# A change to a kernel

A Trainium2 kernel in raw Bass. Each change is traced through the code before it is run; then its result is given, and at the end why.

## The inputs

From the reference program:

~~~python
D_MODEL = 1024
BATCH = 1
SEQ = 512
DEPTH = 2
CHUNK = 64
NORM_EPS = 1e-6
L2_EPS = 1e-6
D_FF = 2816
MACARON_WEIGHT = 0.5
DN_HEADS = 4
DN_HEAD_DIM = 128
DN_WIDTH = DN_HEADS * DN_HEAD_DIM
CONV_K = 4
SWA_Q_HEADS = 8
SWA_KV_HEADS = 2
SWA_GROUP = SWA_Q_HEADS // SWA_KV_HEADS
SWA_HEAD_DIM = 64
SWA_Q_WIDTH = SWA_Q_HEADS * SWA_HEAD_DIM
SWA_KV_WIDTH = SWA_KV_HEADS * SWA_HEAD_DIM
SWA_WINDOW = 128
WINDOW_CHUNKS = SWA_WINDOW // CHUNK
ROPE_THETA = 10000.0
MIX_SPLIT_SIZES = (DN_WIDTH, DN_WIDTH, DN_WIDTH, DN_WIDTH, DN_HEADS, DN_HEADS,
                   SWA_Q_WIDTH, SWA_KV_WIDTH, SWA_KV_WIDTH, D_MODEL, D_MODEL)
MIX_IN_WIDTH = sum(MIX_SPLIT_SIZES)
kernel_name = "hybrid_gdn_swa_macaron_block"
_drawn_inputs = setup_inputs
def setup_inputs(seed: int = 0) -> dict:
    key = jax.random.key(seed)
    ks = jax.random.split(key, 24)
    f32 = jnp.float32
    def dense(k, fan_in, fan_out):
        return jax.random.normal(k, (DEPTH, fan_in, fan_out), f32) * fan_in ** -0.5
    def gain(k, n):
        return 1.0 + 0.02 * jax.random.normal(k, (DEPTH, n), f32)
    dt = jnp.exp(jax.random.uniform(ks[10], (DEPTH, DN_HEADS), f32, math.log(1e-3), math.log(1e-1)))
    return {
        "x": jax.random.normal(ks[0], (BATCH, SEQ, D_MODEL), f32),
        "ffn1_pre_norm": gain(ks[1], D_MODEL),
        "ffn1_w_in": dense(ks[2], D_MODEL, 2 * D_FF),
        "ffn1_w_out": dense(ks[3], D_FF, D_MODEL),
        "ffn1_post_norm": gain(ks[4], D_MODEL),
        "mix_pre_norm": gain(ks[5], D_MODEL),
        "mix_w_in": dense(ks[6], D_MODEL, MIX_IN_WIDTH),
        "dn_conv_w": jax.random.normal(ks[7], (DEPTH, CONV_K, 3 * DN_WIDTH), f32) * CONV_K ** -0.5,
        "dn_a_log": jnp.log(jax.random.uniform(ks[8], (DEPTH, DN_HEADS), f32, 1.0, 16.0)),
        "dn_dt_bias": dt + jnp.log(-jnp.expm1(-dt)),
        "dn_out_norm": gain(ks[9], DN_HEAD_DIM),
        "swa_sinks": jax.random.normal(ks[11], (DEPTH, SWA_Q_HEADS), f32),
        "w_branch_a": dense(ks[12], DN_WIDTH, D_MODEL),
        "w_branch_b": dense(ks[13], SWA_Q_WIDTH, D_MODEL),
        "mix_w_out": dense(ks[14], D_MODEL, D_MODEL),
        "mix_post_norm": gain(ks[15], D_MODEL),
        "ffn2_pre_norm": gain(ks[16], D_MODEL),
        "ffn2_w_in": dense(ks[17], D_MODEL, 2 * D_FF),
        "ffn2_w_out": dense(ks[18], D_FF, D_MODEL),
        "ffn2_post_norm": gain(ks[19], D_MODEL),
    }
def setup_inputs(seed=0):
    import zlib
    import numpy as np
    out = dict(_drawn_inputs(seed))
    spreads = {}
    factors = {'ffn1_post_norm': 2.955,
     'dn_out_norm': 8.839,
     'swa_sinks': 8.0,
     'ffn2_pre_norm': 4.145,
     'ffn2_post_norm': 16.281,
     'mix_post_norm': 3.0}
    for name, (base, spread) in spreads.items():
        noise = np.random.default_rng([zlib.crc32(name.encode()), seed]).standard_normal(out[name].shape)
        drawn = base * np.exp(spread * noise) if base else spread * noise
        out[name] = jnp.asarray(drawn.astype(out[name].dtype))
    for name, factor in factors.items():
        out[name] = (out[name] * factor).astype(out[name].dtype)
    return out
~~~

## The kernel

This version passes the check below. Parts that the changes do not touch are left out, as marked.

~~~python
import concourse.bass as bass
from concourse import mybir
from contextlib import ExitStack
DEPTH, SEQ, D, FF = 2, 512, 1024, 2816
P = 128
KT = D // P
FT = FF // P
TT = SEQ // P
CH = 64
NCH = SEQ // CH
H = 4
EPS = 1e-6
DK_SCALE = float(P) ** -0.5
SWA_SCALE = float(CH) ** -0.5
RING = 4
RAWS = 2
A_CHUNKS = (FT // 2) * (KT // 2)
B_CHUNKS = 24
M_CHUNKS = 56
LAYER_CHUNKS = 2 * (A_CHUNKS + B_CHUNKS) + M_CHUNKS
CHUNK_A = (0, A_CHUNKS + B_CHUNKS + M_CHUNKS)
CHUNK_M = A_CHUNKS + B_CHUNKS
M_UNITS = 36 * 4 + 4 * 2 + 16 * 4
LAYER_UNITS = 2 * 4 * (A_CHUNKS + B_CHUNKS) + M_UNITS
UNIT_A = (0, 4 * (A_CHUNKS + B_CHUNKS) + M_UNITS)
UNIT_M = 4 * (A_CHUNKS + B_CHUNKS)
M_TILES = 38 + 16 + 8
FFN_TILES = 2 * FT + KT
LAYER_TILES = 2 * FFN_TILES + M_TILES
TILE_A = (0, FFN_TILES + M_TILES)
TILE_M = FFN_TILES
HALVES = range(16, 20)
def ends(L, n):
    return L == DEPTH - 1 and n == 2
def out_ks(i):
    return (i,) if i < 2 else (2 * i - 2, 2 * i - 1)
def m_unit(j):
    return UNIT_M + (4 * j if j < 16 else 64 + 2 * (j - 16) if j < 20 else 72 + 4 * (j - 20))
G_PRE, G_POST = (0, 16), (8, 24)
G_MIXPRE, G_MIXPOST = 32, 40
C_CONV = 48
C_ONORM = 96
C_ALOG, C_DT, C_SINK = 97, 101, 105
C_BA = 109
NPAR = C_BA + 64
K_ID, K_ONE, K_TRI, K_STRICT, K_ROT = (P * i for i in range(5))
# ... lines 47 to 49 left out
K_LEV = K_I8 + 8
LEVELS = (4, 5)
TOP = LEVELS[-1]
K_UP, K_BLK = K_LEV + 64 * len(LEVELS), K_LEV + 64 * len(LEVELS) + 64
NCONST = K_BLK + 64
SB = 16
def mix_steps():
    s = {j: [] for j in range(M_CHUNKS)}
    s[3] = [("xnorm",), ("evac", 0), ("evac", 1), ("evac", 2), ("ba",), ("evac", 3), ("conv", 0)]
    s[4] = [("bat",), ("gprep",), ("silu", 0), ("conv", 1)]
    s[5] = [("gsum",), ("conv", 2), ("silu", 1)]
    s[6] = [("conv", 3), ("silu", 2), ("decay", 0), ("decay", 1)]
    s[7] = [("evac", 4), ("evac", 5), ("evac", 6), ("evac", 7), ("silu", 3), ("off", 0), ("off", 1), ("conv", 4)]
    s[8] = [("ktr", 0), ("ktr", 1), ("conv", 5), ("silu", 4)]
    s[9] = [("ktr", 2), ("ktr", 3), ("knorm",), ("conv", 6), ("silu", 5)]
    s[10] = [("conv", 7), ("silu", 6), ("kk", 0), ("kk", 1)]
    s[11] = [("evac", 8), ("evac", 9), ("evac", 10), ("evac", 11), ("silu", 7), ("kk", 2), ("kk", 3), ("conv", 8)]
    s[12] = [("diag",), ("conv", 9), ("silu", 8)]
    s[13] = [("conv", 10), ("silu", 9), ("lst", 0)]
    s[14] = [("conv", 11), ("silu", 10), ("lst", 1), ("solve",)]
    s[15] = [("evac", 12), ("evac", 13), ("evac", 14), ("evac", 15), ("silu", 11), ("lst", 2)]
    s[16] = [("lst", 3), ("lq",), ("rope", 0), ("rope", 1)]
    s[17] = [("rope", 2), ("rope", 3), ("vtr", 0), ("vtr", 1), ("amask",)]
    s[18] = [("qk", 0), ("qk", 1), ("inv1", 0), ("inv1", 1), ("vtr", 2)]
    s[19] = [("evac", 16), ("evac", 17), ("qk", 2), ("qk", 3), ("invp", 0, 4), ("invp", 1, 4), ("vtr", 3), ("rope", 4)]
    s[20] = [("invd", 0, 4), ("invd", 1, 4), ("vwin", 0), ("vwin", 1)]
    s[21] = [("invp", 0, 5), ("invp", 1, 5)]
    s[22] = [("invd", 0, 5), ("invd", 1, 5), ("sc", 0)]
    s[23] = [("evac", i) for i in range(18, 22)] + [("zcp",), ("vx", 0), ("vx", 1)]
    s[24] = [("zx", 0), ("zx", 1)]
    s[25] = [("wt", 0), ("wt", 1)]
    s[26] = [("wt", 2), ("wt", 3)]
    for n in range(NCH):
        if n:
            s[22 + n].append(("sc", n))
        s[23 + n].append(("pt", n))
        s[24 + n].append(("pv", n))
    for t in range(TT):
        s[25 + 3 * t].append(("sv", t))
        s[26 + 3 * t].append(("so", t))
        s[27 + 3 * t].append(("on", t))
        s[28 + 3 * t].append(("otr", t))
    for i in range(4):
        s[24 + i].append(("zsilu", i))
    for g in range(4):
        s[27 + 4 * g] = [("evac", 22 + 4 * g + i) for i in range(4)] + s[27 + 4 * g]
    s[37] += [("ybs", 0), ("ybs", 1)]
    s[38] += [("ybs", 2), ("ybs", 3)]
    s[40] += [("yas", 0)]
    s[41] += [("evac", 38 + i) for i in range(4)] + [("yas", 1)]
    s[42] += [("yas", 2)]
    for b, j in enumerate((43, 45, 47)):
# ... lines 102 to 104 left out
MIX_STEPS = mix_steps()
# ... lines 106 to 140 left out
def count_uses():
    seen, use = {b: 0 for b in (2, 3, 4, 5, 6, 7)}, {}
    for j in range(M_CHUNKS):
        for step in MIX_STEPS[j]:
            for b in banks_of(step):
                use[step, b] = seen[b]
                seen[b] += 1
    for h in range(1, 4):
        use[("lst", h), 5] = use[("lst", 0), 5]
    return use, seen
USE, USES = count_uses()
def block_cols(v, lev, odd):
    s = 1 << lev
    names = " ".join("pabcd"[:len(v.shape) - 1])
    w = v.rearrange(f"{names} (n o s) -> {names} n o s", o=2, s=s)
    return w[:, :, odd, :] if len(v.shape) == 2 else w[:, :, :, odd, :]
def half_cols(v, lev):
    return v.rearrange("p (c n s) -> p c n s", c=8, s=1 << lev)
class Signal:
    def __init__(self, handle, per, grant=0):
        self.h, self.per, self.grant = handle, per, grant
    def at(self, layer, n):
        return layer * self.per + (n + self.grant)
def trunk(nc, wstream, xT, par, consts, rope, out):
    f32, f32r = mybir.dt.float32, mybir.dt.float32r
    ALU, ACT, AX = mybir.AluOpType, mybir.ActivationFunctionType, mybir.AxisListType
    ctx = ExitStack()
    with ctx:
        kb = 1024
        base = -(-nc.sbuf_base // 32) * 32
        top = nc.sbuf_usable_end
        def at(name, shape, off, dt=f32):
            return nc.alloc_sbuf_tensor_at(name, shape, dt, offset=base + int(off))
        X_AT, HHI_AT, HLO_AT = 0, 16 * kb, 60 * kb
# ... lines 175 to 184 left out
        free = [198 * kb]
        def small(name, cols, dt=f32):
            off = free[0]
            free[0] += -(-cols // 8) * 32
            return at(name, [P, cols], off, dt)
# ... lines 190 to 202 left out
        mx, mneg, sm, es, rden = (small(n, 8) for n in ("mx", "mneg", "sm", "es", "rden"))
# ... lines 204 to 211 left out
        Z = at("Z", [P, 16, CH], 48 * kb)
        S = at("S", [P, H, P], 48 * kb)
# ... lines 214 to 222 left out
        NN = at("NN", [P, 16, P], 60 * kb)
        o = at("o", [P, TT, H, P], 60 * kb)
        Zt = at("Zt", [P, 16, CH], 68 * kb)
        kte = at("kte", [P, TT, H, P], 72 * kb)
        cv = at("cv", [P, 4, 516], 80 * kb)
        sq = at("sq", [P, NCH, 4, CH], 80 * kb)
        sk = at("sk", [P, SEQ], 88.5 * kb)
        vwin = at("vwin", [P, NCH, P], 90.5 * kb)
        sv = at("sv", [P, SEQ], 94.5 * kb)
        pexp = at("pexp", [P, 4, P], 94.5 * kb)
        pT = at("pT", [P, 4, P], 96.5 * kb)
        skz = at("skz", [P, 2, SEQ], 98.5 * kb)
        rcs = at("rcs", [P, 2, SEQ], 144 * kb)
        Cs01 = at("Cs01", [P, 16, CH], 148 * kb)
        z = at("z", [P, H, SEQ], 144 * kb)
        gates = at("gates", [P, 16, SEQ], 72 * kb)
# ... lines 239 to 243 left out
        ps = ctx.enter_context(nc.psum_tensor("ps", [P, 8 * SEQ], f32))
        def bank(b, lo=0, n=SEQ, p0=0, p1=P):
            return ps[p0:p1, b * SEQ + lo:b * SEQ + lo + n]
        x_home = nc.dram_tensor("x_home", [P, KT, SEQ], f32).ap()
        dg_home = nc.dram_tensor("dg_home", [8, 16, SB, SB], f32).ap()
        sol_home = nc.dram_tensor("sol_home", [8, 16, SB, SB], f32).ap()
        def sem(name, per, grant=0):
            return Signal(ctx.enter_context(nc.semaphore(name)), per, grant)
# ... lines 252 to 278 left out
        pool_link = sem("pool_link", POOL_LINKS)
        pe_begun, pool_begun = sem("pe_begun", 0), sem("pool_begun", 0)
        misc = {b: sem(f"misc{b}", USES[b]) for b in USES}
# ... lines 282 to 323 left out
        p_norm = sem("p_norm", 8)
# ... lines 325 to 339 left out
        ident, ones = con[:, K_ID:K_ID + P], con[:, K_ONE:K_ONE + P]
        i64 = con[:, K_I64:K_I64 + 64]
        def chunks(v):
            return v.rearrange("p (n c) -> p n c", c=CH)
        def attn_in(i):
            return sq[:, :, i, :] if i < 4 else chunks(sk[:, :])
        def many(v, n):
            return v.rearrange("p (a c) -> p a c", a=1).to_broadcast([P, n, 64])
        def pc(layer, col, n=1):
            return prm[:, bass.ds(layer * NPAR + col, n)]
        ROW = {"x0": 0, "y0": 1, "x1": 2, "y1": 3, "x2": 4, "y2": 5}
        block = ctx.enter_context(nc.Block())
        @block.sync
        def _(sp):
# ... lines 354 to 360 left out
            sp.dma_start(raw[:, 0, :], wstream[2]).then_inc(raw_ready[2].h, 16)
            def load(L, c, cols=1024, s=0):
                s = (s + 3) % RING
                sp.wait_ge(split_done.h, split_done.at(L, c + 3 - RAWS + 1))
                sp.dma_start(raw[:, s % RAWS, 0:cols], wstream[L * LAYER_CHUNKS + (c + 3)][:, 0:cols]).then_inc(raw_ready[s].h, 16)
            def ffn(L, f):
                with sp.Fori(0, FT // 2) as it:
                    for s in range(4):
                        load(L, it * 4 + (CHUNK_A[f] + s), s=s)
                for i in range(B_CHUNKS):
                    load(L, CHUNK_A[f] + A_CHUNKS + i, 512 if i + 3 in (12, 13) else 1024, s=i % RING)
# ... lines 372 to 395 left out
        def _(pe):
            pe.sem_inc(gemm_done.h, 16)
            def mm3(o, s, w, bhi, blo, first, last):
                lh, ll = whi[:, s, w * P:(w + 1) * P], wlo[:, s, w * P:(w + 1) * P]
                pe.matmul(o, lh, bhi, start=first, stop=False)
                pe.matmul(o, lh, blo, start=False, stop=False)
                return pe.matmul(o, ll, bhi, start=False, stop=last)
            def first_chunk(L, c, s, outs, u0, bank_free):
                pe.wait_ge(split_done.h, split_done.at(L, c + 1))
                for i in range(2):
                    pe.wait_ge(u_lo.h, u_lo.at(L, u0 + 2 * s + i + 1))
                    for m, o in enumerate(outs):
                        if s == 0 and i == 0:
                            pe.wait_ge(tile_read.h, tile_read.at(L, bank_free + m + 1))
                        k = 2 * s + i
                        last = mm3(o, s, i * len(outs) + m, uhi[:, k, :], ulo[:, k, :], k == 0, k == KT - 1)
                        if i:
                            last.then_inc(gemm_done.h, 1)
            def chunk(L, c, s, outs, ks, bhi, blo, k0, kn, before=None):
                pe.wait_ge(split_done.h, split_done.at(L, c + 1))
                for m, o in enumerate(outs):
                    if before is not None:
                        before(m)
                    for i, k in enumerate(ks):
                        last = mm3(o, s, i * len(outs) + m, bhi[:, k, :], blo[:, k, :], k == k0, k == kn - 1)
                    last.then_inc(gemm_done.h, 1)
            def stat(acc, o):
                for t in range(TT):
                    last = pe.matmul(o[:, t:t + 1], acc[:, t * P:(t + 1) * P], ones[:, 0:1], start=True, stop=True)
                return last
            def row(r, o):
                for t in range(TT):
                    last = pe.matmul(o[:, t * P:(t + 1) * P], r[:, t:t + 1].to_broadcast([P, P]), ident, start=True, stop=True)
                return last
            def x_stat(L, n):
                pe.wait_ge(con_in.h, 16)
                pe.wait_ge(x_added.h, x_added.at(L, 7 * n))
                stat(tmp[:, 5, :], bank(7)).then_inc(stat_done.h, 1)
            def x_row(L, n):
                pe.wait_ge(rc_done.h, rc_done.at(L, ROW[f"x{n}"] + 1))
                row(rcx, bank(7)).then_inc(row_done.h, 1)
            def y_norm(L, n):
                pe.wait_ge(y_added.h, y_added.at(L, 7 * n + 7))
                pe.wait_ge(y7_out.h, y7_out.at(L, n + 1))
                stat(tmp[:, 2, :], bank(7)).then_inc(stat_done.h, 1)
                pe.wait_ge(rc_done.h, rc_done.at(L, ROW[f"y{n}"] + 1))
                row(rc, bank(7)).then_inc(row_done.h, 1)
# ... lines 443 to 445 left out
                        def before(m, s=s):
                            if s == 0:
                                if norm and m == 0:
                                    pe.wait_ge(tile_read.h, tile_read.at(L, TILE_A[f]))
                                    x_stat(L, 2 * f)
                                if norm and m == 2:
                                    x_row(L, 2 * f)
                                if norm and m == 3:
                                    pe.wait_ge(r_ready.h, r_ready.at(L, ROW[f"x{2 * f}"] + 1))
                                elif not (norm and m == 0):
                                    pe.wait_ge(tile_read.h, tile_read.at(L, it * 4 + (TILE_A[f] - 8 + m + 1)))
# ... lines 457 to 470 left out
                        def before(m, i=i, ks=ks):
                            if i == 0:
                                pe.wait_ge(tile_read.h, tile_read.at(L, tb - 8 + 4 * grp + m + 1))
                            if m == 0 and grp == 0:
                                pe.wait_ge(h_lo.h, h_lo.at(L, f * FT + ks[-1] + 1))
                        chunk(L, 12 * grp + (CHUNK_A[f] + A_CHUNKS + i), i % RING, outs, ks, hhi, hlo, 0, FT, before)
                y_norm(L, 2 * f)
            def use(L, step, b):
                pe.wait_ge(misc_out[b].h, misc_out[b].at(L, USE[step, b]))
            def done(ins, b):
                ins.then_inc(misc[b].h, 1)
            def free_of_waits():
                pe.sem_inc(pe_begun.h, 1)
            def mixer(L):
                def got(step, b):
                    pe.wait_ge(misc_out[b].h, misc_out[b].at(L, USE[step, b] + 1))
                def half(v, a, i):
                    return v[CH * a:CH * a + CH, i, :]
                def do(step):
# ... lines 490 to 583 left out
                    elif k in ("ktr", "vtr"):
                        t, b = step[1], banks_of(step)[0]
                        use(L, step, b)
                        pe.wait_ge(silu_done.h, silu_done.at(L, 8 if k == "vtr" else 4))
                        for h in range(H):
                            src = kq[:, 0, h, t * P:(t + 1) * P] if k == "ktr" else vT[:, h, t * P:(t + 1) * P]
# ... lines 590 to 645 left out
                    elif k == "pt":
                        n = step[1]
                        w = P if n else CH
                        use(L, step, 6)
                        pe.wait_ge(p_norm.h, p_norm.at(L, n + 1))
                        free_of_waits()
                        for b4 in range(4):
                            last = pe.transpose(bank(6, b4 * P, P, 0, w), pexp[:, b4, 0:w], ident)
                        done(last, 6)
                    elif k == "pv":
                        n = step[1]
                        w = P if n else CH
                        use(L, step, 7)
                        got(("pt", n), 6)
                        free_of_waits()
                        for gg in range(2):
# ... lines 662 to 716 left out
                        def before(m, j=j, i=i, g0=g0):
                            if i == 0:
                                prev = (g0 + m - 4 if g0 <= 16 else 14 + m if g0 == 18 and m > 1 else 16 + m if g0 == 18 else g0 + m - 4)
                                pe.wait_ge(tile_read.h, tile_read.at(L, TILE_M + prev + 1 if g0 else TILE_M - 8 + m + 1))
                                if g0 == 18 and m > 1:
                                    pe.wait_ge(misc_out[m].h, misc_out[m].at(L, USES[m]))
# ... lines 723 to 726 left out
                        def before(m, grp=grp, i=i):
                            if i == 0:
                                pe.wait_ge(tile_read.h, tile_read.at(L, TILE_M + 38 + 4 * grp + m - 4 + 1))
                            if m == 0 and grp % 2 == 0:
                                pe.wait_ge(ys_lo.h, ys_lo.at(L, 4 * (grp // 2) + 2 * i + 2))
# ... lines 732 to 734 left out
                        def before(m, grp=grp, i=i):
                            if i == 0 and grp == 1:
                                pe.wait_ge(tile_read.h, tile_read.at(L, TILE_M + 50 + m + 1))
                            if i == 0 and grp == 0:
                                pe.wait_ge(misc_out[4 + m].h, misc_out[4 + m].at(L, USES[4 + m]))
                            if m == 0 and grp == 0:
                                pe.wait_ge(mg_lo.h, mg_lo.at(L, 2 * i + 2))
# ... lines 742 to 750 left out
        def _(act):
            def split(s, slot_free, cols=1024):
                act.wait_ge(raw_ready[s].h, slot_free[0])
                act.wait_ge(gemm_done.h, slot_free[1])
                act.activation(whi[:, s, 0:cols], raw[:, s % RAWS, 0:cols], ACT.Copy).then_inc(hi_done.h, 1)
            def turn(L, c4):
                return L * (LAYER_CHUNKS // RING * 16) + c4
            linked = [0]
            def link(L, ins):
                linked[0] += 1
                ins.then_inc(act_link.h, 1)
                act.wait_ge(act_link.h, act_link.at(L, linked[0]))
            def x_parts(L, n, k, gain, first=False):
                if not first:
                    act.wait_ge(x_new.h, x_new.at(L, 8 * n + k + 1))
                act.activation(uhi[:, k, :], x[:, k, :], ACT.Copy, scale=gain).then_inc(u_hi.h, 1)
                if k >= 2:
                    act.wait_ge(x_added.h, max(k - 2, 1) if first else x_added.at(L, 7 * n + max(k - 2, 1)))
                act.activation(tmp[:, k % 2, :], x[:, k, :], ACT.Square).then_inc(sq_done.h, 1)
            def y_squares(L, n, unit, ms_):
                for m in ms_:
                    r = (m + 4) % 8
                    act.wait_ge(gemm_done.h, gemm_done.at(L, unit + m % 4 + 1))
                    if r >= 2:
                        act.wait_ge(y_added.h, y_added.at(L, 7 * n + max(r - 2, 1)))
                    act.activation(tmp[:, m % 2, :], bank(m), ACT.Square).then_inc(sq_done.h, 1)
                    if m == 7:
                        act.activation(tmp[:, 3, :], bank(7), ACT.Copy).then_inc(y7_out.h, 1)
            def r_copy(L, name, scale):
                act.wait_ge(row_done.h, row_done.at(L, ROW[name] + 1))
                act.activation(rrow[:, :], bank(7), ACT.Copy, scale=scale).then_inc(r_ready.h, 1)
            def boundary(L, n, scale):
                r_copy(L, f"y{n}", scale)
                if ends(L, n):
                    return
                for k in range(KT):
                    gain = pc(L, G_MIXPRE + k) if n == 0 else pc(L, G_PRE[1] + k) if n == 1 else pc(L + 1, G_PRE[0] + k)
                    x_parts(L, n, k, gain)
            def group_out(L, f, it):
                for i in range(2):
                    act.wait_ge(tile_read.h, tile_read.at(L, it * 4 + (TILE_A[f] + 2 * i + 1)))
                    act.activation(tmp[:, 4 + i, :], tmp[:, i, :], ACT.Tanh, scale=0.5).then_inc(ff_tanh.h, 1)
                for i in range(2):
                    act.wait_ge(ff_h.h, ff_h.at(L, it * 2 + (f * FT + i + 1)))
                    act.activation(hhi[:, bass.ds(it * 2 + i, 1), :].rearrange("p a s -> p (a s)") if not isinstance(it, int)
                                   else hhi[:, 2 * it + i, :], tmp[:, 2 + i, :], ACT.Copy, scale=0.5).then_inc(h_hi.h, 1)
            def ffn(L, f):
                def slot(it, s):
                    s3 = (s + 3) % RING
                    t = (CHUNK_A[f] + s + 3) // RING
                    split(s3, (turn(L, it * 16 + 16 * (t + 1)), gemm_done.at(L, it * 16 + (UNIT_A[f] + 4 * s))))
# ... lines 802 to 822 left out
            def mixer(L):
                def ready(step, b):
                    act.wait_ge(misc[b].h, misc[b].at(L, USE[step, b] + 1))
                def do(step):
                    k = step[0]
                    if k == "xnorm":
                        act.activation(bab[:, :].rearrange("p (k c) -> p k c", c=16)[:, :, 0:8], pc(L, C_BA, 64).rearrange("p (k c) -> p k c", c=8),
                                       ACT.Copy).then_inc(ba_hi.h, 1)
                        act.activation(ealog[:, :], pc(L, C_ALOG, 4), ACT.Exp).then_inc(ea_done.h, 1)
                        r_copy(L, "x1", 1.0)
                    elif k == "conv":
# ... lines 834 to 845 left out
                    elif k == "gprep":
# ... lines 847 to 849 left out
                        for t in range(TT):
                            act.activation(beta[:, 4 * t:4 * t + 4], ba[:, 8 * t:8 * t + 4], ACT.Tanh, scale=0.5)
                        act.activation(ga_t[:, :], ga_t[:, :], ACT.Ln, bias=1.0).then_inc(g_act.h, 1)
                    elif k == "gsum":
                        ready(step, 5)
                        act.activation(exs[:, :], bank(5, 0, 48), ACT.Exp).then_inc(misc_out[5].h, 1)
                    elif k == "decay":
                        i = step[1]
# ... lines 858 to 861 left out
                        act.activation(attnT[0:CH, 8 * i:8 * i + 8, 0:CH], src[0:CH, :, :], ACT.Exp)
                        act.activation(attnT[CH:P, 8 * i:8 * i + 8, CH:P], src[CH:P, :, :], ACT.Exp).then_inc(misc_out[6 + i].h, 1)
                    elif k == "off":
                        i = step[1]
                        ready(step, 4 + i)
                        src = bank(4 + i, 0, SEQ, 0, CH).rearrange("p (a c) -> p a c", c=CH)
                        act.activation(NN[0:CH, 8 * i:8 * i + 8, CH:P], src, ACT.Exp)
                        act.activation(attnT[0:CH, 8 * i:8 * i + 8, CH:P], src, ACT.Exp).then_inc(misc_out[4 + i].h, 1)
                    elif k == "ktr":
                        t, b = step[1], banks_of(step)[0]
# ... lines 872 to 892 left out
                    elif k == "zcp":
                        for i in range(2):
                            for b in banks_of(("invd", i, TOP)):
                                act.wait_ge(misc_out[b].h, misc_out[b].at(L, USE[("invd", i, TOP), b] + 1))
                        act.wait_ge(zf_zero.h, zf_zero.at(L, 1))
                        act.activation(Zf[0:CH, :, 0:CH], Z[0:CH, :, :], ACT.Copy)
# ... lines 899 to 922 left out
                        act.activation(wneg[:, :, t * P:(t + 1) * P], bank(b).rearrange("p (h c) -> p h c", c=P), ACT.Copy,
                                       scale=-1.0).then_inc(misc_out[b].h, 1)
                    elif k == "sc":
                        n = step[1]
                        w = P if n else CH
                        act.wait_ge(sc_max.h, sc_max.at(L, n + 1))
                        if n:
                            act.wait_ge(misc[6].h, misc[6].at(L, USE[("pt", n - 1), 6] + 1))
                        act.activation(es[:, 0:4], mneg[:, 4:8], ACT.Exp).then_inc(es_done.h, 1)
                        for b4 in range(4):
                            last = act.activation(pexp[:, b4, 0:w], bank(5, b4 * P, w), ACT.Exp, bias=mneg[:, b4:b4 + 1],
                                                  scale=SWA_SCALE, accum_out=sm[:, b4:b4 + 1])
                        last.then_inc(misc_out[5].h, 1)
                    elif k == "pt":
                        n = step[1]
                        w = P if n else CH
                        ready(step, 6)
                        if n:
                            act.wait_ge(misc[7].h, misc[7].at(L, USE[("pv", n - 1), 7] + 1))
                        act.activation(pT[0:w, :, :], bank(6, 0, SEQ, 0, w).rearrange("p (a c) -> p a c", c=P),
                                       ACT.Copy).then_inc(misc_out[6].h, 1)
# ... lines 944 to 948 left out
                    elif k == "so":
                        t = step[1]
                        if t:
# ... lines 952 to 955 left out
                            last.then_inc(misc_out[7].h, 1)
                        act.wait_ge(misc_out[6].h, misc_out[6].at(L, USE[step, 6] + 1))
                        if t:
                            act.wait_ge(sso_done.h, sso_done.at(L, t))
# ... lines 960 to 973 left out
                    elif k == "ybs":
                        t = step[1]
                        if t == 0:
                            act.wait_ge(misc_out[6].h, misc_out[6].at(L, USE[("so", TT - 1), 6] + 1))
                        act.activation(ybhi[:, t, :], yb[:, t, :], ACT.Copy).then_inc(ys_hi.h, 1)
                    elif k == "yas":
                        h = step[1]
                        if h == 0:
                            act.wait_ge(misc_out[4].h, misc_out[4].at(L, USE[("otr", TT - 1), 4] + 1))
                        act.activation(yahi[:, h, :].rearrange("p (t c) -> p t c", c=P), o[:, :, h, :], ACT.Copy, scale=0.5).then_inc(ys_hi.h, 1)
                    elif k == "evac" and step[1] >= 46:
# ... lines 985 to 1012 left out
        def _(dve):
# ... lines 1014 to 1018 left out
            def link(L, ins):
                linked[0] += 1
                ins.then_inc(dve_link.h, 1)
                dve.wait_ge(dve_link.h, dve_link.at(L, linked[0]))
            def split(L, c, s, cols=1024):
                dve.wait_ge(hi_done.h, hi_done.at(L, c + 1))
                dve.tensor_tensor(wlo[:, s, 0:cols], raw[:, s % RAWS, 0:cols], whi[:, s, 0:cols].bitcast(f32), ALU.subtract) \
                   .then_inc(split_done.h, 1)
            def u_part(L, n, k, gain, first=False):
                dve.wait_ge(u_hi.h, k + 1 if first else u_hi.at(L, 8 * n + k + 1))
                dve.scalar_tensor_tensor(ulo[:, k, :], x[:, k, :], gain, uhi[:, k, :].bitcast(f32), ALU.mult, ALU.subtract) \
                   .then_inc(u_lo.h, 1)
            def y_sums(L, n, ms_):
                for m in ms_:
                    r = (m + 4) % 8
                    if r == 0:
                        continue
                    dve.wait_ge(sq_done.h, sq_done.at(L, 16 * n + r + 1))
                    if r > 1:
                        dve.wait_ge(y_added.h, y_added.at(L, 7 * n + r - 1))
                    dve.tensor_tensor(tmp[:, 2, :], tmp[:, 2 if r > 1 else 0, :], tmp[:, m % 2, :], ALU.add).then_inc(y_added.h, 1)
            def x_sum(L, n, k, first=False):
                dve.wait_ge(sq_done.h, k + 1 if first else sq_done.at(L, 16 * n + 8 + k + 1))
                if k > 1:
                    dve.wait_ge(x_added.h, k - 1 if first else x_added.at(L, 7 * n + k - 1))
                dve.tensor_tensor(tmp[:, 5, :], tmp[:, 5 if k > 1 else 0, :], tmp[:, k % 2, :], ALU.add).then_inc(x_added.h, 1)
            def mean(L, name, src, cols, scale):
                dve.wait_ge(stat_done.h, stat_done.at(L, ROW[name] + 1))
                if ROW[name]:
                    dve.wait_ge(rc_done.h, rc_done.at(L, ROW[name]))
                dve.tensor_scalar(ms[:, 0:cols], src, scale, EPS, ALU.mult, ALU.add).then_inc(ms_done.h, 1)
            def boundary(L, n):
                mean(L, f"y{n}", bank(7, 0, 4), 4, 1.0 / D)
# ... lines 1052 to 1055 left out
                def gain(k):
                    return pc(L, G_MIXPRE + k) if n == 0 else pc(L, G_PRE[1] + k) if n == 1 else pc(L + 1, G_PRE[0] + k)
# ... lines 1058 to 1097 left out
                def group(it, odd):
                    for s in range(4):
                        split(L, it * 4 + (CHUNK_A[f] + s + 3), (s + 3) % RING)
                    group_out(L, f, it, odd)
# ... lines 1102 to 1113 left out
            def mixer(L):
                def ready(step, b):
                    dve.wait_ge(misc[b].h, misc[b].at(L, USE[step, b] + 1))
                def got(step, b):
                    dve.wait_ge(misc_out[b].h, misc_out[b].at(L, USE[step, b] + 1))
                def cols(v, lo, n, w, p0=0, p1=P):
                    return v[p0:p1, lo:lo + n].rearrange("p (a c) -> p a c", c=1).to_broadcast([p1 - p0, n, w])
                def do(step):
# ... lines 1122 to 1261 left out
                    elif k == "solve":
                        dve.wait_ge(tri_in.h, tri_in.at(L, 16))
                        dve.wait_ge(sol_init.h, sol_init.at(L, 1))
                        X = sol[:, 0:SB * SB].rearrange("p (i j) -> p i j", j=SB)
# ... lines 1266 to 1291 left out
                    elif k == "ktr":
# ... lines 1293 to 1297 left out
                        dve.tensor_tensor(kte[:, t, :, :], src, cols(exs, 4 * t, 4, P), ALU.mult)
                        dve.tensor_tensor(ktl[:, t, :, :], src, cols(exs, 16 + 4 * t, 4, P), ALU.mult).then_inc(misc_out[b].h, 1)
                    elif k == "rope":
                        i, b = step[1], banks_of(step)[0]
# ... lines 1302 to 1312 left out
                    elif k == "sc":
                        n = step[1]
                        w = P if n else CH
                        ready(step, 5)
                        link(L, dve.reduce_max(mx[:, 0:4], bank(5).rearrange("p (a c) -> p a c", c=P)[:, :, 0:w], AX.X))
                        link(L, dve.scalar_tensor_tensor(mx[:, 4:8], mx[:, 0:4], SWA_SCALE, pc(L, C_SINK, 4), ALU.mult, ALU.max))
                        link(L, dve.tensor_scalar(mneg[:, 0:4], mx[:, 4:8], -1.0, None, ALU.mult))
                        dve.tensor_tensor(mneg[:, 4:8], pc(L, C_SINK, 4), mneg[:, 0:4], ALU.add).then_inc(sc_max.h, 1)
                        dve.wait_ge(es_done.h, es_done.at(L, n + 1))
                        got(step, 5)
                        link(L, dve.tensor_tensor(rden[:, 0:4], sm[:, 0:4], es[:, 0:4], ALU.add))
                        link(L, dve.reciprocal(rden[:, 4:8], rden[:, 0:4]))
                        dve.tensor_tensor(pexp[:, :, 0:w], pexp[:, :, 0:w], cols(rden, 4, 4, w), ALU.mult).then_inc(p_norm.h, 1)
                    elif k == "sv":
                        t = step[1]
                        ready(step, 4)
                        dve.wait_ge(w_done.h, w_done.at(L, 1))
                        dve.tensor_tensor(vn[:, :, :], bank(4).rearrange("p (h d) -> p h d", d=P), cols(wcol, 4 * t, 4, P), ALU.mult) \
                           .then_inc(misc_out[4].h, 1)
                    elif k == "so":
# ... lines 1333 to 1349 left out
                        else:
                            got(step, 7)
                            dve.tensor_tensor(o[:, t, :, :], src, tmp[:, 2, :].rearrange("p (h d) -> p h d", d=P), ALU.add) \
                               .then_inc(misc_out[6].h, 1)
                    elif k == "on":
                        t = step[1]
                        dve.wait_ge(sso_done.h, sso_done.at(L, t + 1))
                        dve.scalar_tensor_tensor(mo[:, 4 * t:4 * t + 4], sso[:, 4 * t:4 * t + 4], 1.0 / P, eqs[:, 4 * t:4 * t + 4],
                                                 ALU.mult, ALU.add).then_inc(mo_done.h, 1)
                    elif k == "otr":
                        t, b = step[1], 4
                        dve.wait_ge(ro_done.h, ro_done.at(L, t + 1))
                        dve.tensor_tensor(o[:, t, :, :], o[:, t, :, :], cols(ro, 4 * t, 4, P), ALU.mult).then_inc(on_done.h, 1)
                        ready(step, 4)
                        dve.wait_ge(z_done.h, z_done.at(L, 4))
                        dve.scalar_tensor_tensor(o[:, t, :, :], bank(4).rearrange("p (h d) -> p h d", d=P), pc(L, C_ONORM),
                                                 z[:, :, t * P:(t + 1) * P], ALU.mult, ALU.mult).then_inc(misc_out[4].h, 1)
                    elif k == "zsilu":
                        i = step[1]
                        dve.wait_ge(z_tanh.h, z_tanh.at(L, i + 1))
# ... lines 1370 to 1408 left out
        def _(pool):
# ... lines 1410 to 1412 left out
            linked = [0]
            def power(L, name, dst, cols):
                pool.wait_ge(ms_done.h, ms_done.at(L, ROW[name] + 1))
                pool.tensor_tensor(dst[:, 0:cols], ms[:, 0:cols], neghalf[:, 0:cols], ALU.pow).then_inc(rc_done.h, 1)
            def mixer(L):
                def do(step):
# ... lines 1419 to 1421 left out
                    elif k == "knorm":
                        pool.wait_ge(msk_done.h, msk_done.at(L, 1))
                        pool.tensor_tensor(rinv[:, :], msk[:, :], half[:, :], ALU.pow).then_inc(rinv_done.h, 1)
                        pool.wait_ge(w_done.h, w_done.at(L, 1))
                        for i in range(2):
                            pool.wait_ge(misc_out[6 + i].h, misc_out[6 + i].at(L, USE[("decay", i), 6 + i] + 1))
                            pool.wait_ge(misc_out[4 + i].h, misc_out[4 + i].at(L, USE[("off", i), 4 + i] + 1))
                        w = wcol[:, :].rearrange("p (a c) -> p a c", c=1).to_broadcast([P, 16, CH])
                        pool.tensor_tensor(NN[:, :, 0:CH], NN[:, :, 0:CH], w, ALU.mult).then_inc(pool_link.h, 1)
                        pool.wait_ge(pool_link.h, pool_link.at(L, 1))
                        pool.tensor_tensor(NN[0:CH, :, CH:P], NN[0:CH, :, CH:P], w[0:CH, :, :], ALU.mult).then_inc(n_masked.h, 1)
                    elif k == "amask":
                        for i in range(2):
                            pool.wait_ge(misc_out[6 + i].h, misc_out[6 + i].at(L, USE[("decay", i), 6 + i] + 1))
                        pool.tensor_tensor(attnT[0:CH, :, 0:CH], attnT[0:CH, :, 0:CH], many(con[:, K_TRI64:K_TRI64 + 64], 16)[0:CH, :, :],
                                           ALU.mult).then_inc(pool_link.h, 1)
                        pool.wait_ge(pool_link.h, pool_link.at(L, 3))
                        pool.tensor_tensor(attnT[CH:P, :, CH:P], attnT[CH:P, :, CH:P], many(con[:, K_TRI64:K_TRI64 + 64], 16)[CH:P, :, :],
                                           ALU.mult).then_inc(a_masked.h, 1)
                        pool.wait_ge(a_masked.h, a_masked.at(L, 1))
                    elif k == "zcp":
                        for i in range(2):
                            for b in banks_of(("invd", i, TOP)):
                                pool.wait_ge(misc_out[b].h, misc_out[b].at(L, USE[("invd", i, TOP), b] + 1))
                        pool.memset(Zf[:, :, 0:CH], 0.0).then_inc(zf_zero.h, 1)
                    elif k == "on":
# ... lines 1448 to 1450 left out
                    elif k == "diag":
                        for i in range(2):
                            s8 = slice(8 * i, 8 * i + 8)
                            for t in (2 * i, 2 * i + 1):
                                b = banks_of(("kk", t))[0]
                                pool.wait_ge(misc_out[b].h, misc_out[b].at(L, USE[("kk", t), b] + 1))
                            pool.tensor_tensor(Cs[:, s8, :], NN[:, s8, 0:CH], many(con[:, K_UP:K_UP + 64], 8), ALU.mult).then_inc(c_done.h, 1)
                        pool.memset(sol[:, :], 0.0).then_inc(pool_link.h, 1)
                        pool.wait_ge(pool_link.h, pool_link.at(L, 2))
                        pool.memset(sol[:, :].rearrange("p (i k) -> p i k", k=SB + 1)[:, :, 0:1], 1.0).then_inc(sol_init.h, 1)
                    elif k == "invp":
                        i, lev = step[1], step[2]
                        s8 = slice(8 * i, 8 * i + 8)
                        if lev == LEVELS[0]:
                            if i == 0:
                                pool.wait_ge(z1_done.h, z1_done.at(L, 2))
                        else:
                            last = ("invp", i, lev - 1)
                            b = banks_of(last)[0]
                            pool.wait_ge(misc[b].h, misc[b].at(L, USE[last, b] + 1))
                        pool.tensor_tensor(Cs[:, s8, :], NN[:, s8, 0:CH], many(con[:, K_LEV + 64 * (lev - LEVELS[0]):][:, 0:64], 8),
                                           ALU.mult).then_inc(c_done.h, 1)
                        if lev > LEVELS[0]:
                            used = ("invd", i, lev - 1)
                            pool.wait_ge(misc[banks_of(used)[1]].h, misc[banks_of(used)[1]].at(L, USE[used, banks_of(used)[1]] + 1))
                            pool.sem_inc(pool_begun.h, 1)
                        pool.memset(Pm[:, s8, :], 0.0).then_inc(p_zero.h, 1)
# ... lines 1478 to 1488 left out
                pool.dma_start(x_home, x[:, :, :]).then_inc(x_out.h, 16)
                pool.dma_start(rcs[:, :, :], rope).then_inc(rope_in.h, 16)
                pool.memset(cv[:, :, 0:3], 0.0).then_inc(pad_zero.h, 1)
                pool.memset(attnT[:, :, 0:CH], 0.0).then_inc(a_zero.h, 1)
# ... lines 1493 to 1509 left out
DVE_LINKS = 100
ACT_LINKS = 2
POOL_LINKS = 3
def constants():
# ... lines 1514 to 1536 left out
    rope = np.stack([np.tile(np.cos(ang), (4, 1)), np.tile(np.sin(ang), (4, 1))], 1)
    return c, np.ascontiguousarray(rope.astype(np.float32))
def lay_out(a):
# ... lines 1540 to 1543 left out
    for l in range(DEPTH):
        c = [l * LAYER_CHUNKS]
        def put(w, k, tiles):
            b = np.stack([w[P * kk:P * kk + P, t] for kk in k for t in tiles], 1)
            ws[c[0], :, :b.shape[1] * P] = b.reshape(P, -1)
            c[0] += 1
        def ffn(w_in, w_out):
            for g in range(FT // 2):
                tiles = [np.arange(o + P * (2 * g + i), o + P * (2 * g + i) + P) for i in range(2) for o in (0, FF)]
                for s in range(4):
                    put(w_in, (2 * s, 2 * s + 1), tiles)
            for g in range(2):
                tiles = cols(512 * (1 - g), 4)
                for i in range(12):
                    put(w_out, out_ks(i), tiles)
        def cols(o, n):
            return [np.arange(o + P * m, o + P * m + P) for m in range(n)]
        ffn(a["ffn1_w_in"][l], a["ffn1_w_out"][l])
# ... lines 1562 to 1582 left out
        conv = a["dn_conv_w"][l]
# ... lines 1584 to 1595 left out
def kernel(**inputs):
# ... lines 1597 to 1602 left out
    con, rope = constants()
# ... lines 1604 to 1606 left out
    for name, v in (("wstream", ws), ("xT", xT), ("par", par), ("con", con), ("rope", rope)):
        arrays[f"in_{name}_dram"] = v
        args.append(nc.dram_tensor(f"in_{name}_dram", v.shape, _mybir.dt.from_np(v.dtype), kind="ExternalInput").ap())
    args.append(nc.dram_tensor("out_0_dram", (P, KT, SEQ), _mybir.dt.float32, kind="ExternalOutput").ap())
    trunk(nc, *args)
    r = _run(nc, [arrays], core_ids=[0])
    got = r.results[0]["out_0_dram"]
    return _np.ascontiguousarray(got.transpose(1, 0, 2).reshape(D, SEQ).T)[None]
~~~

## The check

Each version is built for the chip and then run in the instruction-level simulator with its race detector on. The run must end, and the outputs must be finite and agree with the reference within bounds. A version can fail by a data race, a semaphore race, a deadlock, NaN or inf, wrong values, a read of memory that it has not written, or a refusal by the build. The simulator fills memory that was never written with NaN and refuses most reads of bytes that still belong to an earlier tile.

## Change 1, to the kernel above

~~~diff
--- before.py
+++ after.py
@@ -59,7 +59,7 @@
     s[4] = [("bat",), ("gprep",), ("silu", 0), ("conv", 1)]
     s[5] = [("gsum",), ("conv", 2), ("silu", 1)]
     s[6] = [("conv", 3), ("silu", 2), ("decay", 0), ("decay", 1)]
-    s[7] = [("evac", 4), ("evac", 5), ("evac", 6), ("evac", 7), ("silu", 3), ("off", 0), ("off", 1), ("conv", 4)]
+    s[7] = [("evac", 4), ("evac", 5), ("evac", 6), ("evac", 7), ("silu", 3), ("off", 0), ("off", 1), ("amask",), ("conv", 4)]
     s[8] = [("ktr", 0), ("ktr", 1), ("conv", 5), ("silu", 4)]
     s[9] = [("ktr", 2), ("ktr", 3), ("knorm",), ("conv", 6), ("silu", 5)]
     s[10] = [("conv", 7), ("silu", 6), ("kk", 0), ("kk", 1)]
@@ -69,7 +69,7 @@
     s[14] = [("conv", 11), ("silu", 10), ("lst", 1), ("solve",)]
     s[15] = [("evac", 12), ("evac", 13), ("evac", 14), ("evac", 15), ("silu", 11), ("lst", 2)]
     s[16] = [("lst", 3), ("lq",), ("rope", 0), ("rope", 1)]
-    s[17] = [("rope", 2), ("rope", 3), ("vtr", 0), ("vtr", 1), ("amask",)]
+    s[17] = [("rope", 2), ("rope", 3), ("vtr", 0), ("vtr", 1)]
     s[18] = [("qk", 0), ("qk", 1), ("inv1", 0), ("inv1", 1), ("vtr", 2)]
     s[19] = [("evac", 16), ("evac", 17), ("qk", 2), ("qk", 3), ("invp", 0, 4), ("invp", 1, 4), ("vtr", 3), ("rope", 4)]
     s[20] = [("invd", 0, 4), ("invd", 1, 4), ("vwin", 0), ("vwin", 1)]
@@ -82,13 +82,15 @@
     for n in range(NCH):
         if n:
             s[22 + n].append(("sc", n))
-        s[23 + n].append(("pt", n))
-        s[24 + n].append(("pv", n))
+        s[23 + n].insert(0, ("scn", n))
+        s[24 + n].append(("pt", n))
+        s[25 + n].append(("pv", n))
     for t in range(TT):
         s[25 + 3 * t].append(("sv", t))
         s[26 + 3 * t].append(("so", t))
         s[27 + 3 * t].append(("on", t))
-        s[28 + 3 * t].append(("otr", t))
+        s[28 + 3 * t].insert(0, ("onm", t))
+        s[29 + 3 * t].append(("otr", t))
     for i in range(4):
         s[24 + i].append(("zsilu", i))
     for g in range(4):
@@ -229,7 +231,7 @@
         sk = at("sk", [P, SEQ], 88.5 * kb)
         vwin = at("vwin", [P, NCH, P], 90.5 * kb)
         sv = at("sv", [P, SEQ], 94.5 * kb)
-        pexp = at("pexp", [P, 4, P], 94.5 * kb)
+        pexp = [at(f"pexp{i}", [P, 4, P], (94.5, 88.5)[i] * kb) for i in range(2)]
         pT = at("pT", [P, 4, P], 96.5 * kb)
         skz = at("skz", [P, 2, SEQ], 98.5 * kb)
         rcs = at("rcs", [P, 2, SEQ], 144 * kb)
@@ -650,7 +652,7 @@
                         pe.wait_ge(p_norm.h, p_norm.at(L, n + 1))
                         free_of_waits()
                         for b4 in range(4):
-                            last = pe.transpose(bank(6, b4 * P, P, 0, w), pexp[:, b4, 0:w], ident)
+                            last = pe.transpose(bank(6, b4 * P, P, 0, w), pexp[n % 2][:, b4, 0:w], ident)
                         done(last, 6)
                     elif k == "pv":
                         n = step[1]
@@ -926,11 +928,11 @@
                         n = step[1]
                         w = P if n else CH
                         act.wait_ge(sc_max.h, sc_max.at(L, n + 1))
-                        if n:
-                            act.wait_ge(misc[6].h, misc[6].at(L, USE[("pt", n - 1), 6] + 1))
+                        if n >= 2:
+                            act.wait_ge(misc[6].h, misc[6].at(L, USE[("pt", n - 2), 6] + 1))
                         act.activation(es[:, 0:4], mneg[:, 4:8], ACT.Exp).then_inc(es_done.h, 1)
                         for b4 in range(4):
-                            last = act.activation(pexp[:, b4, 0:w], bank(5, b4 * P, w), ACT.Exp, bias=mneg[:, b4:b4 + 1],
+                            last = act.activation(pexp[n % 2][:, b4, 0:w], bank(5, b4 * P, w), ACT.Exp, bias=mneg[:, b4:b4 + 1],
                                                   scale=SWA_SCALE, accum_out=sm[:, b4:b4 + 1])
                         last.then_inc(misc_out[5].h, 1)
                     elif k == "pt":
@@ -1318,11 +1320,14 @@
                         link(L, dve.scalar_tensor_tensor(mx[:, 4:8], mx[:, 0:4], SWA_SCALE, pc(L, C_SINK, 4), ALU.mult, ALU.max))
                         link(L, dve.tensor_scalar(mneg[:, 0:4], mx[:, 4:8], -1.0, None, ALU.mult))
                         dve.tensor_tensor(mneg[:, 4:8], pc(L, C_SINK, 4), mneg[:, 0:4], ALU.add).then_inc(sc_max.h, 1)
+                    elif k == "scn":
+                        n = step[1]
+                        w = P if n else CH
                         dve.wait_ge(es_done.h, es_done.at(L, n + 1))
-                        got(step, 5)
+                        got(("sc", n), 5)
                         link(L, dve.tensor_tensor(rden[:, 0:4], sm[:, 0:4], es[:, 0:4], ALU.add))
                         link(L, dve.reciprocal(rden[:, 4:8], rden[:, 0:4]))
-                        dve.tensor_tensor(pexp[:, :, 0:w], pexp[:, :, 0:w], cols(rden, 4, 4, w), ALU.mult).then_inc(p_norm.h, 1)
+                        dve.tensor_tensor(pexp[n % 2][:, :, 0:w], pexp[n % 2][:, :, 0:w], cols(rden, 4, 4, w), ALU.mult).then_inc(p_norm.h, 1)
                     elif k == "sv":
                         t = step[1]
                         ready(step, 4)
@@ -1356,10 +1361,12 @@
                         dve.wait_ge(sso_done.h, sso_done.at(L, t + 1))
                         dve.scalar_tensor_tensor(mo[:, 4 * t:4 * t + 4], sso[:, 4 * t:4 * t + 4], 1.0 / P, eqs[:, 4 * t:4 * t + 4],
                                                  ALU.mult, ALU.add).then_inc(mo_done.h, 1)
-                    elif k == "otr":
-                        t, b = step[1], 4
+                    elif k == "onm":
+                        t = step[1]
                         dve.wait_ge(ro_done.h, ro_done.at(L, t + 1))
                         dve.tensor_tensor(o[:, t, :, :], o[:, t, :, :], cols(ro, 4 * t, 4, P), ALU.mult).then_inc(on_done.h, 1)
+                    elif k == "otr":
+                        t = step[1]
                         ready(step, 4)
                         dve.wait_ge(z_done.h, z_done.at(L, 4))
                         dve.scalar_tensor_tensor(o[:, t, :, :], bank(4).rearrange("p (h d) -> p h d", d=P), pc(L, C_ONORM),
@@ -1428,14 +1435,14 @@
                             pool.wait_ge(misc_out[4 + i].h, misc_out[4 + i].at(L, USE[("off", i), 4 + i] + 1))
                         w = wcol[:, :].rearrange("p (a c) -> p a c", c=1).to_broadcast([P, 16, CH])
                         pool.tensor_tensor(NN[:, :, 0:CH], NN[:, :, 0:CH], w, ALU.mult).then_inc(pool_link.h, 1)
-                        pool.wait_ge(pool_link.h, pool_link.at(L, 1))
+                        pool.wait_ge(pool_link.h, pool_link.at(L, 2))
                         pool.tensor_tensor(NN[0:CH, :, CH:P], NN[0:CH, :, CH:P], w[0:CH, :, :], ALU.mult).then_inc(n_masked.h, 1)
                     elif k == "amask":
                         for i in range(2):
                             pool.wait_ge(misc_out[6 + i].h, misc_out[6 + i].at(L, USE[("decay", i), 6 + i] + 1))
                         pool.tensor_tensor(attnT[0:CH, :, 0:CH], attnT[0:CH, :, 0:CH], many(con[:, K_TRI64:K_TRI64 + 64], 16)[0:CH, :, :],
                                            ALU.mult).then_inc(pool_link.h, 1)
-                        pool.wait_ge(pool_link.h, pool_link.at(L, 3))
+                        pool.wait_ge(pool_link.h, pool_link.at(L, 1))
                         pool.tensor_tensor(attnT[CH:P, :, CH:P], attnT[CH:P, :, CH:P], many(con[:, K_TRI64:K_TRI64 + 64], 16)[CH:P, :, :],
                                            ALU.mult).then_inc(a_masked.h, 1)
                         pool.wait_ge(a_masked.h, a_masked.at(L, 1))
@@ -1456,7 +1463,7 @@
                                 pool.wait_ge(misc_out[b].h, misc_out[b].at(L, USE[("kk", t), b] + 1))
                             pool.tensor_tensor(Cs[:, s8, :], NN[:, s8, 0:CH], many(con[:, K_UP:K_UP + 64], 8), ALU.mult).then_inc(c_done.h, 1)
                         pool.memset(sol[:, :], 0.0).then_inc(pool_link.h, 1)
-                        pool.wait_ge(pool_link.h, pool_link.at(L, 2))
+                        pool.wait_ge(pool_link.h, pool_link.at(L, 3))
                         pool.memset(sol[:, :].rearrange("p (i k) -> p i k", k=SB + 1)[:, :, 0:1], 1.0).then_inc(sol_init.h, 1)
                     elif k == "invp":
                         i, lev = step[1], step[2]
~~~

### Trace

1. The diff, hunk by hunk.
- `s[7]`, `s[17]`: `amask` (Pool, `attnT`, `pool_link`, `a_masked`) moves from 17 to 7.
- Loops: new `("scn", n)` at the front of 23+n, `pt` to 24+n, `pv` to 25+n (banks 6, 7); new `("onm", t)` at the front of 28+3t, `otr` (bank 4) to 29+3t.
- `pexp`: two buffers, 94.5 and 88.5 kb.
- PE `pt`, ACT `sc`: index `n % 2`; ACT waits for `pt` n-2 in place of n-1.
- DVE `sc` is split into `sc` and `scn`; DVE `otr` into `onm` and `otr`.
- Pool link targets: knorm 2, amask 1, diag 3.

2. Pool links. The new Pool order is amask (7), knorm (9), diag (12). amask increments `pool_link` to 1 and waits for 1; knorm 2 and 2; diag 3 and 3. `POOL_LINKS = 3` gives layer 1 targets 4, 5, 6. The counts agree.

3. Is `attnT` complete when amask runs at 7? amask waits for `misc_out[6 + i]` at `USE[("decay", i), 6 + i] + 1`, which the second ACT Exp write of each half increments, and decay is at step 6. ACT `off` still writes `attnT[0:CH, ..., CH:P]`; amask touches `[0:CH, ..., 0:CH]` and `[CH:P, ..., CH:P]`, both disjoint from it. knorm at 9 already waits for `off` before touching `NN`. Readers of the masked `attnT` belong to `qk` or `so`, at 16 or later. The startup memset of `attnT` comes before decay's data, which amask waits for. Closed on the printed lines.

4. Uses of banks. `count_uses` walks `MIX_STEPS`, so `USE` follows the new order. `banks_of` is left out; how it treats `scn` and `onm` is not printed, but bankless steps such as `zcp` and `zsilu` already pass through it. DVE waits for ACT's release of bank 5 through `got(("sc", n), 5)`, a key that exists. `got(step, 5)` would not have worked for `scn`, and it was changed.

5. Order in the lists. s[24] becomes scn 1, zx 0, zx 1, pt 0, sc 2, zsilu 0. s[25]: scn 2, wt 0, wt 1, pv 0, pt 1, sc 3, sv 0, zsilu 1. s[27] and s[31] get evac in front of scn 4 and scn 8's place (there is no scn 8; s[30] has scn 7). Last trips: sc 7 at 29, scn 7 at 30, pt 7 at 31, pv 7 at 32.

6. Deadlock? ACT sc 2 waits for PE pt 0, which precedes it in s[24]. PE pt 0 waits `p_norm` 1 from DVE scn 0 in s[23]. scn 0 waits `es_done` 1 and ACT's bank 5 release from s[22]. ACT pt n waits for pv n-1, which sits just before pt n in s[24+n]. PE pt 1 waits for scn 1, in s[24]. For n = 7: ACT sc 7 (29) waits pt 5 (29), appended earlier in that list; scn 7 at 30; pt 7 at 31. Every printed wait points backward in the common list.

7. The single small buffers `mx`, `mneg`, `sm`, `es`, `rden`. Can DVE sc 1 overwrite `mneg` while ACT sc 0 reads it? In s[23] scn 0 is first and waits for both `es_done` and `misc_out[5]`; sc 1 comes after it. Can ACT sc 1 overwrite `sm` and `es` while DVE reads them? ACT waits `sc_max` 2, which comes after scn 0's linked add. `rden[4:8]` is rewritten only by a later reciprocal on the in-order Vector queue, behind several links. Closed. The number of DVE links per layer is unchanged.

8. `pexp` slots. n = 0 uses 94.5, n = 1 uses 88.5, n = 2 returns to 94.5 after `USE[("pt", 0), 6] + 1`. pt 0 had itself waited for scn 0's write, so that write is done too. n = 7 uses slot 1 after pt 5. The columns agree: `w` is 64 for n = 0 in writer, normaliser and transpose. n = 1 writes all 128 columns of its slot before they are read.

9. Bytes of slot 1: 4·128·4 = 2048 B, 88.5 to 90.5 kb, exactly `sk`. `cv` ends at 80 kb + 8256 B, below 88.07; `vwin` begins at 90.5. So the question is who reads `sk` after ACT sc 1 (step 23). `sk` is reached through `attn_in(4)`, the rope 4 input of step 19. The PE score lines are left out; `skz` with `[P, 2, SEQ]` looks like the per-KV-head operand, in which case `sk` is dead after the copy. If DVE made that copy, `sc_max` 2 orders ACT after it. A direct PE read of `sk` in sc n would make this fail, but no printed line shows one.

10. `gates` at 72 kb spans 88.5 in tiles 8 and 9, and slot 0 in tiles 11 and 12. Evacs 22 to 37 are 16 tiles in groups at 27, 31, 35, 39. If tile i goes to `gates[i]`, group 0 covers 72–80 (`kte`), group 1 80–88 (`sq`, last used by sc 7 at 29), group 2 88–96, group 3 96–104. pt 7 at 31 and pv 7 at 32 lie before the PE chunk of 35, and its completion is what `gemm_done` reports. The Trainium skill's TensorE page says matmuls complete in program order. The mapping itself is unprinted, but it fits the old aliases.

11. `pT` and bank 6. ACT pt n rewrites `pT` after `misc[7]` of pv n-1; PE pv n waits `got(("pt", n), 6)`. Bank 6 alternates with `so`, each PE use waiting on the running count `USE[step, b]`, so the ACT and DVE increments of `misc_out[6]` stay chained. ybs 0 at 37 waits for so 3 (35), still after pv 7 at 32.

12. `onm`/`otr`. onm t at 28+3t waits `ro_done` t+1 from on t at 27+3t, then raises `on_done`. sv t+1 (28+3t) now takes bank 4 before otr t (29+3t); both release `misc_out[4]` on DVE, in the same list order. In s[29], otr 0 stands before so 1. Last: on 3 at 36, onm 3 at 37, otr 3 at 38; yas 0 at 40 waits for otr 3. `z_done` 4 comes from zsilu 3 at 27, before otr 0 at 29. The dropped local `b` is not used: the release names `misc_out[4]`. otr's write to `o[:, t]` still follows `ready(step, 4)`, so after PE has read it.

13. Operands: the new Pool, DVE and ACT operands are the same SBUF shapes as before and no Pool operand lies in PSUM. `pexp[n % 2][:, :, 0:w]` indexes a list, and every printed use of `pexp` was changed (PE, ACT, two in DVE).

14. Weighing. No printed line gives a fault: links, list order, bank counts and small-buffer reuse all close. The riskiest new access is ACT sc 1's write over `sk`; it is closed by `act.wait_ge(sc_max.h, ...)` as far as DVE is the last reader, with the unprinted score operand as the remaining doubt, and a data race or wrong values as its form. The forecast is a pass.

Verdict before the run: it passes the check (chance of passing: 84 in 100).

### Result

The version passed the check. It also gave the right result on a Trainium2 chip.

## Why change 1 passed

A near version deadlocked:

~~~text
DeadlockException: Deadlock detected!
simulate(): machine quiescent with 8 timeline(s) still parked — deadlock:
  Core 0: PL waits for an instruction of its own.
  The program has branches, so an instruction said to be still to come may never run.
  Core 0: PL is stuck at I-15720 (TensorTensor, kernel.py:1446): pool_link (Sem134) is 1 and must be >= 3. PL I-15729 (TensorTensor, kernel.py:1437) would add 1, but comes 5 instructions after this wait, on the same engine; 4 more instructions would add to it.
[cut]
~~~

From that version to this one:

~~~diff
--- before.py
+++ after.py
@@ -1436,5 +1436,5 @@
                         w = wcol[:, :].rearrange("p (a c) -> p a c", c=1).to_broadcast([P, 16, CH])
                         pool.tensor_tensor(NN[:, :, 0:CH], NN[:, :, 0:CH], w, ALU.mult).then_inc(pool_link.h, 1)
-                        pool.wait_ge(pool_link.h, pool_link.at(L, 1))
+                        pool.wait_ge(pool_link.h, pool_link.at(L, 2))
                         pool.tensor_tensor(NN[0:CH, :, CH:P], NN[0:CH, :, CH:P], w[0:CH, :, :], ALU.mult).then_inc(n_masked.h, 1)
                     elif k == "amask":
@@ -1443,5 +1443,5 @@
                         pool.tensor_tensor(attnT[0:CH, :, 0:CH], attnT[0:CH, :, 0:CH], many(con[:, K_TRI64:K_TRI64 + 64], 16)[0:CH, :, :],
                                            ALU.mult).then_inc(pool_link.h, 1)
-                        pool.wait_ge(pool_link.h, pool_link.at(L, 3))
+                        pool.wait_ge(pool_link.h, pool_link.at(L, 1))
                         pool.tensor_tensor(attnT[CH:P, :, CH:P], attnT[CH:P, :, CH:P], many(con[:, K_TRI64:K_TRI64 + 64], 16)[CH:P, :, :],
                                            ALU.mult).then_inc(a_masked.h, 1)
@@ -1464,5 +1464,5 @@
                             pool.tensor_tensor(Cs[:, s8, :], NN[:, s8, 0:CH], many(con[:, K_UP:K_UP + 64], 8), ALU.mult).then_inc(c_done.h, 1)
                         pool.memset(sol[:, :], 0.0).then_inc(pool_link.h, 1)
-                        pool.wait_ge(pool_link.h, pool_link.at(L, 2))
+                        pool.wait_ge(pool_link.h, pool_link.at(L, 3))
                         pool.memset(sol[:, :].rearrange("p (i k) -> p i k", k=SB + 1)[:, :, 0:1], 1.0).then_inc(sol_init.h, 1)
                     elif k == "invp":
~~~

The easiest place to break is Pool's numbered chain `pool_link`. Each `wait_ge` carries a literal equal to its increment's place in Pool's program order. In the kernel before the change that order was `knorm` (step 9), `diag` (12), `amask` (17), with targets 1, 2, 3. Moving `amask` to `s[7]` makes it first. The passing version therefore has `pool_link.at(L, 1)` in `amask`, 2 in `knorm` and 3 in `diag`. With `POOL_LINKS = 3`, layer 1 needs 4, 5, 6.

The near version kept the old literals. Its `amask` raised the semaphore once and then waited for 3. The message reads `pool_link (Sem134) is 1 and must be >= 3`. It names PL I-15729, 5 instructions later on the same engine, and 4 more increments: 2 remaining in layer 0 and 3 in layer 1, five in all. All lie behind the wait. The deciding rule comes from the code and the message: an in-order engine cannot meet a wait with its own later increments.

The stale targets in `knorm` and `diag` would not block. Each would be met by the preceding block's increment and so stop covering its own instruction (not run).

The reuse of the small softmax buffers and of the two `pexp` slots among themselves holds on printed lines: `scn n` precedes `sc n+1`, so `mneg`, `sm` and `es` are consumed before reuse, and `pexp[n % 2]` is refilled only after `pt` n-2.

The trace in hindsight. The forecast was right. Step 2 decided it: it put amask, knorm and diag in the new order and matched targets 1, 2, 3 and 4, 5, 6 to the increments, which is exactly what the near version lacked. Steps 5 to 8 and 12 recount correctly against the printed loops. Some steps rested on left-out lines: step 3 (readers of `attnT` at 16 or later), step 4 (`banks_of` for `scn` and `onm`), step 9 (the last reader of `sk`) and step 10 (the mapping of evacs to `gates`). The pass settles the doubts of steps 9 and 10 for the simulator with its race detector; the chip run adds a right result.

To carry over. When a step that increments and waits on a numbered same-engine chain moves past other users of that chain, recount every literal target in the new program order: too high a target deadlocks, and too low a one no longer covers its own instruction.
